# A change to a kernel

A Trainium2 kernel in raw Bass. Each change is traced through the code before it is run; then its result is given, and at the end why.

## The inputs

From the reference program:

~~~python
D_MODEL = 1024
BATCH = 1
SEQ = 256
DEPTH = 1
HG_HEADS = 8
HG_DK = 128
HG_DV = 128
HG_WIDTH = HG_HEADS * HG_DK
HG_VWIDTH = HG_HEADS * HG_DV
HG_CHUNK = 64
NSA_HEADS = 16
NSA_KV = 4
NSA_GROUP = NSA_HEADS // NSA_KV
NSA_DH = 64
NSA_WIDTH = NSA_HEADS * NSA_DH
NSA_KVW = NSA_KV * NSA_DH
CMP_LEN = 32
CMP_STRIDE = 16
CMP_HIDDEN = 256
SEL_BLOCK = 64
SEL_TOPK = 16
WINDOW = 512
Q_BLOCK = 64
ROPE_THETA = 500000.0
ROPE_DIM = NSA_DH // 4
D_FF = 4 * D_MODEL
PLE_DIM = 256
EPS = 1e-6
NEG = -1e30
IN_SIZES = [HG_WIDTH, HG_WIDTH, HG_VWIDTH, HG_VWIDTH,
            NSA_WIDTH, 6 * NSA_KVW, 3 * NSA_HEADS,
            D_MODEL, D_MODEL]
N_IN = int(sum(IN_SIZES))
SPLIT_POINTS = [int(v) for v in np.cumsum(IN_SIZES)[:-1]]
HEAD_DIM = 64
MOBA_HEADS = 8
MOBA_BLOCK = 256
MOBA_TOPK = 3
DSA_HEADS = 8
DSA_MAX_TOPK = 256
IDX_HEADS = 8
IDX_DIM = 64
N_GROUPS = 4
EXPERTS_PER_GROUP = 8
N_EXPERTS = N_GROUPS * EXPERTS_PER_GROUP
EXPERT_TOPK = 2
EXPERT_FF = 512
Q_CHUNK = 128
def setup_inputs(seed=0):
    out = dict(first_inputs(seed))
    for name, value in second_inputs(seed + 1).items():
        if name != "x":
            out[name + "_2"] = value
    return out
def setup_inputs(seed=0):
    import zlib
    import numpy as np
    out = dict(_drawn_inputs(seed))
    spreads = {}
    factors = {'cmp_pe_k': 6.751,
     'g_mix_2': 5.526,
     'g_ffn_2': 2.842,
     'b_group_2': 7.408,
     'b_expert_2': 8.0,
     'g_final_2': 2.839}
    for name, (base, spread) in spreads.items():
        noise = np.random.default_rng([zlib.crc32(name.encode()), seed]).standard_normal(out[name].shape)
        drawn = base * np.exp(spread * noise) if base else spread * noise
        out[name] = jnp.asarray(drawn.astype(out[name].dtype))
    for name, factor in factors.items():
        out[name] = (out[name] * factor).astype(out[name].dtype)
    return out
~~~

## The kernel

This version passes the check below. Parts that the changes do not touch are left out, as marked.

~~~python
import math
from contextlib import ExitStack
import numpy as np
import concourse.bass as bass
from concourse import mybir
TAPS = False
F32 = mybir.dt.float32
I32 = mybir.dt.int32
U32 = mybir.dt.uint32
ALU = mybir.AluOpType
ACT = mybir.ActivationFunctionType
AX = mybir.AxisListType
# ... lines 13 to 42 left out
class Queue:
# ... lines 44 to 52 left out
    def op(self, fn, *tokens):
        self.wait(*tokens)
        self.n += 1
        self.items.append((fn, self.sem))
        return self.now()
    def group(self, fns, *tokens):
        self.wait(*tokens)
        for fn in fns[:-1]:
            self.items.append((fn, None))
        return self.op(fns[-1])
    def dma(self, out, in_, sem, total, *tokens):
        self.wait(*tokens)
        self.items.append((lambda e: e.dma_start(out, in_), (sem, 16)))
        return (sem, total)
    def now(self):
        return (self.sem, self.n) if self.n else None
    def two_ways(self):
        self.saved, self.before, self.items = (self.n, dict(self.reached)), self.items, []
# ... lines 71 to 79 left out
    def emit(self, eng, items):
        for fn, s in items:
            if fn is None:
                eng.wait_ge(s[0], s[1])
# ... lines 84 to 89 left out
def build(nc, A, out):
    ctx = ExitStack()
    with ctx:
        def sb(name, cols, dt=F32, parts=128):
            return ctx.enter_context(nc.sbuf_tensor(name, [parts, cols], dt))
# ... lines 95 to 97 left out
        AR = sb("arena", 14 * 2048)
        def U(i, n=1, off=0):
            return AR[:, i * 2048 + off:i * 2048 + off + int(n * 2048)]
        cst = sb("cst", C_N)
        PS = [ctx.enter_context(nc.psum_tensor(f"ps{i}", [128, 1024], F32)) for i in range(4)]
        s_pe, s_act, s_dve, s_pool = sem("s_pe"), sem("s_act"), sem("s_dve"), sem("s_pool")
        s_slab = [sem(f"s_slab{i}") for i in range(NR + 4)]
        s_c, s_x, s_cols, s_rows, s_w, s_out = (sem(n) for n in ("s_c", "s_x", "s_cols", "s_rows", "s_w", "s_out"))
        s_row2 = sem("s_row2")
        s_late = sem("s_late")
        pe, act, dve, pool, sp = Queue(s_pe), Queue(s_act), Queue(s_dve), Queue(s_pool), Queue(None)
# ... lines 109 to 111 left out
        X = U(0).rearrange("p (m n) -> p m n", m=2)
# ... lines 113 to 118 left out
        rowb = [sb("rowb0", 1024), sb("rowb1", 1024)]
# ... lines 120 to 128 left out
        def slab(src, a, slot=None):
            k = slot
            if slot is None:
                k = order[at_slab["n"] % len(order)]
                at_slab["n"] += 1
            loads[k] += 1
            cc = src.shape[-1]
            dst = ring[k][:, 0:a * cc].rearrange("p (a n) -> p a n", a=a)
            tok = sp.dma(dst, src, s_slab[k], 16 * loads[k], slab_users[k])
            return dst, tok, k
        def done(k, tok):
            slab_users[k] = tok
        w_in = A["w_in"][0].rearrange("(p c) n -> p c n", c=8)
        w_in2 = A["w_in_2"][0].rearrange("(p c) n -> p c n", c=8)
# ... lines 143 to 159 left out
        unit_users = [None] * 4
        at = {"unit": 0}
        kept = set()
        def unit():
            while at["unit"] % 4 in kept:
                at["unit"] += 1
            i = at["unit"] % 4
            at["unit"] += 1
            return PS[i], i
        def mm(out_, l, r, s, e, skip=False):
            return lambda q: q.matmul(out_, l, r, start=s, stop=e, skip_group_check=skip)
        def tr(out_, in_, k=128):
            return lambda q: q.transpose(out_, in_, cst[0:k, C_ID:C_ID + k])
        tapsem = sem("tap")
        taps = []
        def tap(name, ap, *tokens):
            if TAPS:
                taps.append(name)
                o = nc.dram_tensor("tap_" + name, list(ap.shape), F32, kind="ExternalOutput").ap()
                sp.dma(o, ap, tapsem, 0, *tokens)
                for q_ in (pe, act, dve, pool):
                    q_.wait((tapsem, 16 * len(taps)))
        st = sb("stats", 64)
        def rsqrt(v, y, t, tok):
            tok = dve.op(lambda q: q.tensor_scalar(y.bitcast(I32), v.bitcast(I32), -0.5, 1597463007.0, ALU.mult, ALU.add), tok)
            tok = dve.op(lambda q: q.tensor_scalar(v, v, -0.5, None, ALU.mult), tok)
            for _ in range(3):
                tok = dve.op(lambda q: q.tensor_tensor(t, y, y, ALU.mult), tok)
                tok = dve.op(lambda q: q.tensor_tensor(t, t, v, ALU.mult), tok)
                tok = dve.op(lambda q: q.scalar_tensor_tensor(y, t, 1.5, y, ALU.add, ALU.mult), tok)
            return tok
        junk = sb("junk", 1024)
        def column(k):
            return st[:, k:k + 1]
        def rsqrt1(v, y, t, tok):
            tok = dve.op(lambda q: q.tensor_scalar(y.bitcast(I32), v.bitcast(I32), -0.5, 1597463007.0, ALU.mult, ALU.add), tok)
            tok = dve.op(lambda q: q.tensor_scalar(v, v, -0.5, None, ALU.mult), tok)
            for _ in range(3):
                tok = dve.op(lambda q: q.scalar_tensor_tensor(t, y, v, y, ALU.mult, ALU.mult), tok)
                tok = dve.op(lambda q: q.scalar_tensor_tensor(y, t, 1.5, y, ALU.add, ALU.mult), tok)
# ... lines 200 to 257 left out
        def project(W, tok_w, k, lhs, nk, toks, evac, width=512):
            P, i = unit()
            fns = []
            for m in range(2):
                for c in range(nk):
                    fns.append(mm(P[:, m * 512:m * 512 + width], lhs[:, c, m * 128:m * 128 + 128], W[:, c, :], c == 0, c == nk - 1))
            t = pe.group(fns, tok_w, toks, unit_users[i])
            if k is not None:
                done(k, t)
            unit_users[i] = evac(P, t)
            return unit_users[i]
# ... lines 269 to 278 left out
        def halves(src, lhs, nk, toks, evac):
            held = {}
            def step(m):
                if m == 0:
                    held["s"] = slab(src, nk)
                W, tw, k = held["s"]
# ... lines 285 to 291 left out
        def gate_steps(src, Gd, r, got, guard):
            steps = []
            for i in range(2):
                def ev(P, m, t, i=i):
                    a = act.op(lambda q: q.activation(Gd[:, m, i * 512:i * 512 + 512], P, ACT.Sigmoid, scale=column(r + m)), t, guard)
                    got[m].append(a)
                    return a
                steps += halves(src(i), XT, 8, t_u, ev)
            return steps
        def weigh_steps(src, lhs, nk, toks, Gd, got, into=None, total=None):
            steps = []
            for i in range(2):
                def ev(P, m, t, i=i):
                    g = Gd[:, m, i * 512:i * 512 + 512]
                    a = dve.op(lambda q: q.tensor_tensor(g, P, g, ALU.mult), t, got[m])
                    if into is None:
                        total[m].append(a)
                    else:
                        o = into[:, m, i * 512:i * 512 + 512]
                        total[m].append(pool.op(lambda q: q.tensor_tensor(o, o, g, ALU.add), a, total[m]))
                    return a
# ... lines 313 to 329 left out
        def pm(P):
            return P[:, :].rearrange("p (m n) -> p m n", m=2)
        XT = U(1).rearrange("p (c t) -> p c t", c=8)
        SC1, SC1Q, SC2, SC3, SC4 = 32, 34, 36, 38, 40
        t_u = turn(X, XT, cols[:, 0:8], [[t_x, t_c], [t_x, t_c]], t_cols)
# ... lines 335 to 370 left out
        for i in range(2):
            W, tw, k = slab(w_in[:, :, 1024 + i * 512:1536 + i * 512], 8)
# ... lines 373 to 378 left out
        for i in range(2):
            W, tw, k = slab(w_in[:, :, i * 512:i * 512 + 512], 8)
            project_t(W, tw, k, XT, t_u, ev_q(i))
        P, i = unit()
# ... lines 383 to 385 left out
        unit_users[i] = t
# ... lines 387 to 436 left out
        for i in range(2):
            W, tw, k = slab(w_in[:, :, 2048 + i * 512:2560 + i * 512], 8)
# ... lines 439 to 452 left out
        for i in range(2):
            W, tw, k = slab(w_in[:, :, 3072 + i * 512:3584 + i * 512], 8)
# ... lines 455 to 477 left out
        def scaled(dst, r, toks, *more):
            def ev(P, m, t):
                d, c = dst[:, m, :], column(r + m)
                if m:
                    a = act.op(lambda q: q.activation(d, P, ACT.Copy, scale=c), t, list(more))
                else:
                    a = dve.op(lambda q: q.tensor_scalar(d, P, c, None, ALU.mult), t, list(more))
                toks.append(a)
                return a
# ... lines 487 to 497 left out
        for c in range(8):
# ... lines 499 to 511 left out
            if c > 0:
                S = Sst[c % 2]
# ... lines 514 to 569 left out
        GB = U(6).rearrange("p (m n) -> p m n", m=2)
# ... lines 571 to 596 left out
        for n, (off, dst) in {"kc": (0, KCT), "vc": (256, VCT), "ks": (512, KST), "kw": (1024, KWT)}.items():
            kd[n] = []
            for m in range(2):
                src = KV[:, m, off:off + 256].rearrange("p (g d) -> p g d", g=4).unsqueeze(2).broadcast_to([128, 4, 2, 64])
                dm = dup[:, m * 512:m * 512 + 512]
                eng = (pool, dve)[m]
# ... lines 603 to 625 left out
        P, i = unit()
# ... lines 627 to 630 left out
        unit_users[i] = t_gt
# ... lines 632 to 638 left out
        for j, (n, src, wn) in enumerate((("kc", KCT, "cmp_wk1"), ("vc", VCT, "cmp_wv1"))):
# ... lines 640 to 651 left out
            W, tw, k = slab(A[wn][0].rearrange("(l p) n -> p l n", p=128), 16)
# ... lines 653 to 673 left out
        P, i = unit()
# ... lines 675 to 699 left out
        unit_users[i] = t_vcm[-1]
# ... lines 701 to 707 left out
        def attention(m, heads, q_of, k_of, v_of, mask, PT, finish, *tokens):
# ... lines 709 to 714 left out
            def scores():
# ... lines 716 to 726 left out
                for a in range(H):
                    t = act.op(lambda q, a=a: q.activation(S3[:, a, :], S3[:, a, :], ACT.Exp, bias=nm[:, a:a + 1],
                                                           accum_out=su[:, a:a + 1]), t)
                state["e"] = t
            def turned():
                P, i = unit()
                fns = [tr(P[:, (a * (m + 1) + kt) * 128:(a * (m + 1) + kt) * 128 + 128], S3[:, a, kt * 128:kt * 128 + 128])
                       for a in range(H) for kt in range(m + 1)]
                t = pe.group(fns, state["e"], unit_users[i])
                aux[("f", b)] = t
                t = act.op(lambda q: q.activation(PT[b], P[:, :], ACT.Copy), t, aux.get(("p", b)))
                unit_users[i] = t
                state["p"] = t
            def values():
                P, i = unit()
                fns = []
                for a, h in enumerate(heads):
                    for kt in range(m + 1):
                        x = (a * (m + 1) + kt) * 128
                        fns.append(mm(P[:, a * 64:a * 64 + 64], PT[b][:, x:x + 128], v_of(h, kt), kt == 0, kt == m))
                t = pe.group(fns, state["p"], unit_users[i])
# ... lines 748 to 764 left out
        cmask = sb("cmask", 256)
# ... lines 766 to 771 left out
        t_pz = pool.op(lambda q: q.memset(PCs[:, :], 0.0), dve.now(), act.now())
        cn, cs = sb("cn", 16), sb("cs", 16)
        for m in range(2):
            P, i = unit()
            fns = []
            for h in range(16):
                g, pp = h // 4, 64 * (h % 2)
                x = (h % 2) * 512 + (h // 2) * 32
                fns.append(mm(P[:, x:x + 15], QT[pp:pp + 64, h // 2, m * 128:m * 128 + 128],
                              KCM[pp:pp + 64, g * 16:g * 16 + 15], True, True))
            t = pe.group(fns, qt_toks, t_kcm, unit_users[i])
            fill(1)
            A3 = PC3[:, :, 0:15]
            ma = cst[:, C_CMPA + m * 16:C_CMPA + m * 16 + 15].unsqueeze(1).broadcast_to([128, 16, 15])
            mb = cst[:, C_CMPB + m * 16:C_CMPB + m * 16 + 15].unsqueeze(1).broadcast_to([128, 16, 15])
            t0 = [t, t_pz, pe.now()]
            for par in range(2):
                P3 = P[:, par * 512:par * 512 + 256].rearrange("p (h b) -> p h b", h=8)[:, :, 0:15]
                t = dve.op(lambda q, o=A3[:, par:16:2, :], P3=P3, ma=ma: q.tensor_tensor(o, P3, ma[:, 0:8, :], ALU.add), t0)
            t = dve.op(lambda q, A3=A3: q.tensor_reduce(cn[:, :], A3, axis=AX.X, op=ALU.max), t)
            t = dve.op(lambda q, A3=A3: q.tensor_tensor(A3, A3, cn[:, :].unsqueeze(2).broadcast_to([128, 16, 15]), ALU.subtract), t)
            t = act.op(lambda q, A3=A3: q.activation(A3, A3, ACT.Exp), t)
            t = dve.op(lambda q, A3=A3: q.tensor_reduce(cs[:, :], A3, axis=AX.X, op=ALU.add), t)
            t = dve.op(lambda q: q.reciprocal(cs[:, :], cs[:, :]), t)
            t = dve.op(lambda q, m=m: q.tensor_tensor(coef[:, m * 16:m * 16 + 16], cs[:, :], gt3[:, m, 0:16], ALU.mult), t, t_gt)
            t = dve.op(lambda q, A3=A3, mb=mb: q.tensor_tensor(A3, A3, mb, ALU.mult), t)
            pe_t = pe.group([tr(P[:, 512 + g * 128:640 + g * 128], PCs[:, g * 128:g * 128 + 128]) for g in range(4)], t)
            pt = ttmp[:, :]
            t = act.op(lambda q, P=P: q.activation(pt, P[:, 512:1024], ACT.Copy), pe_t, pe.now())
            unit_users[i] = t
            P, i = unit()
            t = pe.group([mm(P[:, g * 256:g * 256 + 256], pt[:, g * 128:g * 128 + 128], VB[:, g * 256:g * 256 + 256], True, True)
                          for g in range(4)], t_vcm, unit_users[i], act.now())
            t = dve.op(lambda q, m=m, P=P: q.tensor_tensor(OB[:, m], P[:, :].rearrange("p (h d) -> p h d", h=16),
                                                           coef[:, m * 16:m * 16 + 16].unsqueeze(2).broadcast_to([128, 16, 64]),
# ... lines 807 to 809 left out
        tap("ocmp", U(11), cmp_t)
        tmpo = sb("tmpo", 512)
        ob_tok = {0: [cmp_t[0]], 1: [cmp_t[1]]}
        csel = sb("csel", 16)
        def fin_nsa(branch):
            def f(m, heads, P, su, t):
                H = len(heads)
                cc = csel[:, 0:H]
                a = dve.op(lambda q: q.reciprocal(cc, su), t, dve.now())
                a = dve.op(lambda q: q.tensor_tensor(cc, cc, gt3[:, m, branch * 16 + heads[0]:branch * 16 + heads[0] + H], ALU.mult), a)
                o = tmpo[:, 0:H * 64].rearrange("p (h d) -> p h d", h=H)
                a = dve.op(lambda q: q.tensor_tensor(o, P[:, 0:H * 64].rearrange("p (h d) -> p h d", h=H),
                                                     cc.unsqueeze(2).broadcast_to([128, H, 64]), ALU.mult), a, pool.now())
                ob = OB[:, m, heads[0]:heads[0] + H]
                ob_tok[m] = [pool.op(lambda q: q.tensor_tensor(ob, ob, o, ALU.add), a, ob_tok[m])]
# ... lines 825 to 828 left out
        fillers += weigh_steps(half_of(pc8(A["w_branch_a"][0])), YAT, 8, t_yat, GA, ga_t, None, mg_t)
# ... lines 830 to 841 left out
        tap("yb", U(11), ob_tok[0], ob_tok[1])
# ... lines 843 to 846 left out
        for step in weigh_steps(half_of(pc8(A["w_branch_b"][0])), YBT, 8, t_ybt, GB, gb_t, GA, mg_t):
            step()
        def wout(wname, M, MTt, mg_):
            t_mt = turn(M, MTt, None, mg_)
            parts, ii = [[], []], []
            for i in range(2):
                W, tw, k = slab(pc8(A[wname][0])[:, :, i * 512:i * 512 + 512], 8)
                def ev(P, t, i=i):
                    for m in range(2):
                        parts[m].append((slice(i * 512, i * 512 + 512), P[:, m * 512:m * 512 + 512], t))
                    return t
                ii.append(at["unit"] % 4)
                project(W, tw, k, MTt, 8, t_mt, ev)
            return parts, ii
        MG = U(10).rearrange("p (m n) -> p m n", m=2)
        MTT = U(4).rearrange("p (c t) -> p c t", c=8)
        parts, ii = wout("w_out", GA, MTT, [mg_t[0], mg_t[1]])
        t_h = norm_add(parts, MG, rowb[0], t_small)
# ... lines 865 to 870 stand in the diff
        ff_toks = []
        for i in range(8):
            W, tw, k = slab(pc8(A["w_up"][0])[:, :, i * 512:i * 512 + 512], 8)
            def ev(P, t, i=i):
                o = U(2, 0.5, i * 1024)
                r = act.op(lambda q: q.activation(o, P[:, :], ACT.Relu), t, pe.now())
# ... lines 877 to 882 stand in the diff
            fns = []
            for c in range(4):
                for m in range(2):
                    for n in range(2):
                        fns.append(mm(PY[m][0][:, n * 512:n * 512 + 512], FF[:, 4 * s_ + c, m * 128:m * 128 + 128],
# ... lines 888 to 918 stand in the diff
                r = act.op(lambda q: q.activation(GB[:, :, i * 512:i * 512 + 512], pm(P), ACT.Sigmoid), t)
# ... lines 920 to 934 stand in the diff
        t_u = turn(X, XT, cols[:, 16:24], t_h)
        t_rs = row_scale(X, SC3, t_h)
        for m in range(2):
# ... lines 938 to 944 stand in the diff
        stg_free = [None, None]
        RT = U(12).rearrange("p (j n) -> p j n", j=4)
        rt_free = [None]
        tT, tV = {}, {}
        nst = 0
        def rope_full(dst, P3, nh, *tokens):
            outs = []
            cb = cst[:, C_C2:C_C2 + 64].rearrange("p (m d) -> p m d", m=2).unsqueeze(2).broadcast_to([128, 2, nh, 32])
            sb_ = cst[:, C_S2:C_S2 + 64].rearrange("p (m d) -> p m d", m=2).unsqueeze(2).broadcast_to([128, 2, nh, 32])
            s4 = P3.rearrange("p m (h d) -> p m h d", d=64)
            d4 = dst.rearrange("p m (h d) -> p m h d", d=64)
            x1, x2 = s4[:, :, :, 0:32], s4[:, :, :, 32:64]
            tt = [RT[:, j, 0:64 * nh].rearrange("p (m h d) -> p m h d", m=2, h=nh) for j in range(4)]
            for o, x, y in ((tt[0], x1, cb), (tt[1], x2, sb_), (tt[2], x1, sb_), (tt[3], x2, cb)):
                a = dve.op(lambda q, o=o, x=x, y=y: q.tensor_tensor(o, x, y, ALU.mult), list(tokens), rt_free[0], t_tab)
            b1 = pool.op(lambda q: q.tensor_tensor(d4[:, :, :, 0:32], tt[0], tt[1], ALU.subtract), a, list(tokens))
            b2 = pool.op(lambda q: q.tensor_tensor(d4[:, :, :, 32:64], tt[2], tt[3], ALU.add))
            rt_free[0] = b2
            return a, b2
        def turn4(n, S, b2):
            T4 = dstT[n].rearrange("p (c t) -> p c t", c=4)
            P2, i2 = unit()
            fns = [tr(P2[:, (m * 4 + c) * 128:(m * 4 + c) * 128 + 128], S[:, m, c * 128:c * 128 + 128]) for m in range(2) for c in range(4)]
            t2 = pe.group(fns, b2, unit_users[i2])
            r = []
            for m in range(2):
                pv = P2[:, m * 512:m * 512 + 512].rearrange("p (c t) -> p c t", c=4)
                sc = 0.125 if n in ("qa", "qb") else 1.0
# ... lines 973 to 981 stand in the diff
                tV[n] = tl
            else:
                b = nst % 2
                nst += 1
                S = STG[b].rearrange("p (m n) -> p m n", m=2)
                hold = {}
                def ev(P, t, S=S, b=b, hold=hold):
                    a, b2 = rope_full(S, pm(P), 8, t, stg_free[b])
                    hold["b2"] = b2
                    return a
                project(W, tw, k, XT, 8, t_u, ev)
                pend.append((n, S, hold["b2"], b))
            while len(pend) > 1 or (pend and j == len(names) - 1):
# ... lines 995 to 1019 stand in the diff
        DM = U(8, 0.25, 1024)
        m8 = sb("m8", 8)
        QI = dstT["qi"].rearrange("p (c t) -> p c t", c=4)
        t_dm = []
        rl_free = [pe.now(), t_u]
        GA2 = U(11).rearrange("p (m n) -> p m n", m=2)
        GB2 = U(10).rearrange("p (m n) -> p m n", m=2)
        ga_t, gb_t, mg_t = [[], []], [[], []], [[], []]
        fillers += gate_steps(lambda i: w_in2[:, :, 3656 + i * 512:4168 + i * 512], GA2, SC3, ga_t, t_u)
        for m in range(2):
            nk = 128 * (m + 1)
            sc = SCO[:, m * 256:m * 256 + nk]
            wk = WRK[:, m * 256:m * 256 + nk]
# ... lines 1033 to 1035 left out
            for h0 in range(0, 8, 8 // (m + 1)):
                H = 8 // (m + 1)
                P, i = unit()
                tp = pe.group([mm(P[:, (a % 2) * 512 + (a // 2) * nk:(a % 2) * 512 + (a // 2) * nk + nk], QI[64 * ((h0 + a) % 2):64 * ((h0 + a) % 2) + 64, (h0 + a) // 2, m * 128:m * 128 + 128],
                                  KIT[64 * ((h0 + a) % 2):64 * ((h0 + a) % 2) + 64, 0:nk], True, True) for a in range(H)],
                              tT["qi"], t_ki, unit_users[i])
                for par in range(2):
                    pv = P[:, par * 512:par * 512 + 512].rearrange("p (h s) -> p h s", h=H // 2)
                    ta = act.op(lambda q, pv=pv, RLV=RLV, h0=h0, H=H, par=par: q.activation(RLV[:, h0 + par:h0 + H:2, :], pv, ACT.Relu),
                                tp, rl_free, dve.now())
                unit_users[i] = ta
                for h in range(h0, h0 + H):
                    w1_ = wi3[:, m, h:h + 1]
                    if h == 0:
                        t = dve.op(lambda q, sc=sc, RLV=RLV, w1_=w1_: q.tensor_scalar(sc, RLV[:, 0, :], w1_, None, ALU.mult), ta, t_wi)
                    else:
                        t = dve.op(lambda q, sc=sc, RLV=RLV, w1_=w1_, h=h: q.scalar_tensor_tensor(sc, RLV[:, h, :], w1_, sc, ALU.mult, ALU.add), ta, t)
            cmk = cmask[:, 128:256] if m == 0 else cmask[:, 0:256]
            t = dve.op(lambda q, wk=wk, sc=sc, cmk=cmk: q.tensor_tensor(wk, sc, cmk, ALU.add), t, t_cm)
# ... lines 1055 to 1059 left out
        fillers += gate_steps(lambda i: w_in2[:, :, 4680 + i * 512:5192 + i * 512], GB2, SC3, gb_t, t_dm)
# ... lines 1061 to 1064 left out
        def fin2(w):
            def f(m, heads, P, su, t):
                H = len(heads)
                cc = csel[:, 0:H]
                a = dve.op(lambda q: q.reciprocal(cc, su), t, dve.now())
                a = dve.op(lambda q: q.tensor_tensor(OO[w][:, m, heads[0]:heads[0] + H], P[:, 0:H * 64].rearrange("p (h d) -> p h d", h=H),
                                                     cc.unsqueeze(2).broadcast_to([128, H, 64]), ALU.mult), a)
# ... lines 1072 to 1075 left out
        for w, (qn, kn, vn) in enumerate((("qa", "ka", "va"), ("qb", "kb", "vb"))):
# ... lines 1077 to 1079 left out
            for m in range(2):
                mask = (cmask[:, 128:256] if m == 0 else cmask[:, 0:256]) if w == 0 else DM[:, m * 256:m * 256 + 128 * (m + 1)]
                for h0 in range(0, 8, 8 // (m + 1)):
                    jobs.append(attention(
# ... lines 1084 to 1087 left out
                        mask, PT2, fin2(w), tT[qn], tT[kn], tV[vn], t_dm if w else t_cm, pe.now()))
        pipeline(jobs, 1)
        tap("o2", U(6), fin_toks)
# ... lines 1091 to 1093 left out
        for w in range(2):
            P, i = unit()
            o2 = OO[w].rearrange("p m h d -> p m (h d)")
            t = pe.group([tr(P[:, (m * 4 + c) * 128:(m * 4 + c) * 128 + 128], o2[:, m, c * 128:c * 128 + 128]) for m in range(2) for c in range(4)],
                         fin_toks, unit_users[i])
            for m in range(2):
                r = act.op(lambda q, w=w, m=m, P=P: q.activation(OT[w][:, :, m * 128:m * 128 + 128],
                                                                P[:, m * 512:m * 512 + 512].rearrange("p (c t) -> p c t", c=4), ACT.Copy), t)
            unit_users[i] = r
            ot.append(r)
            t_ot = [t, act.now()]
        M2T = U(12).rearrange("p (c t) -> p c t", c=8)
        for step in (weigh_steps(half_of(cp4(A["w_proj_a_2"][0])), OT[0], 4, ot, GA2, ga_t, None, mg_t)
                     + weigh_steps(half_of(cp4(A["w_proj_b_2"][0])), OT[1], 4, ot, GB2, gb_t, GA2, mg_t)):
            step()
        pe_proj = pe.now()
# ... lines 1110 to 1113 left out
        GL, EL, GM, GI, EM, EI = small(16), small(64), small(16), small(16), small(16), small(16)
        IX, NG, GE, EE, GS2 = small(16).bitcast(U32), small(8), small(8), small(4), small(4)
        OH = [small(64), small(64)]
        GT = small(64)
# ... lines 1118 to 1123 left out
        for x in range(2):
            t = dve.op(lambda q, x=x: q.tensor_scalar(IO1[:, 32 * x:32 * x + 32], cst[:, C_IOTA:C_IOTA + 32], 1.0 + 32 * x, None, ALU.add), t)
        t_gl = dve.op(lambda q: q.memset(GL, -3e38), t)
        wide = lambda n, e, x=None: slab(A[n][0, e].rearrange("(p c) n -> p c n", c=8), 8, x)
        deep = lambda e, x=None: slab(A["w2_2"][0, e].rearrange("(c p) n -> p c n", p=128), 4, x)
# ... lines 1129 to 1135 left out
        pe_out = pe.now()
        take("w3_2", 0, NR)
        take("w1_2", 1, NR + 1)
        t_h = []
        for m in range(2):
            t_h.append([dve.op(lambda q, m=m, cs=cs, P=P: q.tensor_tensor(X[:, m, cs], P, X[:, m, cs], ALU.add), t) for cs, P, t in parts[m]])
        for x in ii:
            unit_users[x] = t_h
        tap("x2", U(0), t_h)
        t_t = turn(X, XT, cols[:, 24:32], t_h)
        t_rs = row_scale(X, SC4, t_h)
# ... lines 1147 to 1153 left out
        P, i = unit()
        t = pe.group([mm(P[:, m * 512:m * 512 + 36], XT[:, c, m * 128:m * 128 + 128], rw[:, c, :], c == 0, c == 7)
                      for m in range(2) for c in range(8)], t_t, t_small, unit_users[i])
        two = lambda v, n: v.rearrange("p (m n) -> p m n", m=2) if n is None else v.rearrange("p (m n) -> p m n", m=2)[:, :, n:n + 1]
        for a0, a1, o in ((0, 4, GL), (4, 36, EL)):
            for m in range(2):
                w = a1 - a0
                o_ = (GL[:, m * 8:m * 8 + 4], EL[:, m * 32:m * 32 + 32])[o is EL]
                t = dve.op(lambda q, P=P, m=m, o_=o_, a0=a0, a1=a1: q.scalar_tensor_tensor(
                    o_, P[:, m * 512 + a0:m * 512 + a1], column(SC4 + m), routb[:, a0:a1], ALU.mult, ALU.add), t, t_rs, t_gl)
        unit_users[i] = t
# ... lines 1165 to 1170 left out
        t = best(GL, 8, GM, GI, t)
        t = dve.op(lambda q: q.tensor_tensor(two(NG, None), cst[:, C_IOTA:C_IOTA + 4].unsqueeze(1).broadcast_to([128, 2, 4]),
                                             two(GI, 0).broadcast_to([128, 2, 4]), ALU.not_equal), t)
        t = dve.op(lambda q: q.scalar_tensor_tensor(EL.rearrange("p (g e) -> p g e", e=8), NG.unsqueeze(2).broadcast_to([128, 8, 8]), NEG,
                                                    EL.rearrange("p (g e) -> p g e", e=8), ALU.mult, ALU.add), t)
        t = best(EL, 32, EM, EI, t)
        iob = cst[:, C_IOTA:C_IOTA + 32].unsqueeze(1).broadcast_to([128, 2, 32])
        for n in range(2):
            t = dve.op(lambda q, n=n: q.tensor_tensor(two(OH[n], None), iob, two(EI, n).broadcast_to([128, 2, 32]), ALU.is_equal), t)
        t = dve.op(lambda q: q.tensor_tensor(MB, OH[0], OH[1], ALU.add), t)
        P, i = unit()
        t = pe.group([mm(P[:, 0:32], LT, MB[:, 0:32], True, True),
                      mm(P[:, 32:64], ONE, MB[:, 0:32], True, False), mm(P[:, 32:64], LT, MB[:, 32:64], False, True),
                      mm(P[:, 64:96], ONE, MB[:, 0:32], True, False), mm(P[:, 64:96], ONE, MB[:, 32:64], False, True)],
                     t, t_one2, unit_users[i])
        t = dve.op(lambda q, P=P: q.scalar_tensor_tensor(RK, P[:, 0:64], 1.0, MB, ALU.add, ALU.mult), t)
        t_rk = t
# ... lines 1188 to 1210 stand in the diff
        for q_ in (pe, act, dve, pool, sp):
            q_.wait(t_mx)
            q_.two_ways()
        CAP = 64
        def few():
            OUTS = [PS[0], PS[1]]
            banks = [PS[2][:, 0:512], PS[2][:, 512:1024], PS[3][:, 0:512], PS[3][:, 512:1024]]
            bank_users = [unit_users[2], unit_users[2], unit_users[3], unit_users[3]]
            nb = {"n": 0}
            def bank():
                i = nb["n"] % 4
                nb["n"] += 1
                return banks[i], i
            PK = [U(1)[:, j * 256:j * 256 + 256] for j in range(2)]
# ... lines 1225 to 1232 left out
            def of_pair(v, k):
                return v.rearrange("p (m e) -> p m e", m=2)[:, :, 2 * k:2 * k + 2].unsqueeze(3).broadcast_to([128, 2, 2, CAP])
            slot_no = IO1.unsqueeze(1).unsqueeze(1).broadcast_to([128, 2, 2, CAP])
            def gather(k):
# ... lines 1237 to 1239 left out
                t0 = dve.op(lambda q: q.tensor_tensor(PK[b].rearrange("p (m s) -> p m s", m=2), PK[b].rearrange("p (m s) -> p m s", m=2),
                                                      st[:, SC4:SC4 + 2].unsqueeze(2).broadcast_to([128, 2, 128]), ALU.mult), t0)
                for half in range(2):
                    B, i = bank()
                    t = pe.group([mm(B[:, (c % 4) * 128:(c % 4) * 128 + 128], X[:, m, c:1024:8], PK[b][:, m * 128:m * 128 + 128], m == 0, m == 1)
                                  for c in range(4 * half, 4 * half + 4) for m in range(2)], t0, bank_users[i])
                    g = cols[:, 24 + 4 * half:28 + 4 * half].unsqueeze(2).broadcast_to([128, 4, 128])
# ... lines 1247 to 1249 left out
            def up(e):
# ... lines 1251 to 1253 left out
                for j, n in enumerate(("w1_2", "w3_2")):
                    W, tw, k = early.get((n, e)) or wide(n, e)
                    t = pe.group([mm(B[64 * f:64 * f + 64, j * 256:j * 256 + 256], rhs[:, c, :], W[:, c, f * 256:f * 256 + 256], c == 0, c == 7)
                                  for c in range(8) for f in range(2)], tw, xe[e // 2], bank_users[i])
                    done(k, t)
# ... lines 1259 to 1261 left out
            def turn_h(e):
                b = e % 2
                B, i = bank()
                th[e] = pe.group([tr(B[:, j * 128:j * 128 + 128], GH[b][:, j * 128:j * 128 + 128]) for j in range(2)], hid[e], bank_users[i])
                ht[e] = bank_users[i] = act.op(lambda q: q.activation(HT[e % 4], B[:, 0:256], ACT.Copy), th[e], dn.get(e // 2 - 2))
            def gates(k):
                b = k % 2
                pg = PG[b].rearrange("p (m e s) -> p m e s", m=2, e=2)
                t = dve.op(lambda q: q.tensor_tensor(pg, slot_no, of_pair(RK, k), ALU.is_equal), t_rk, t_gates, gtt.get(k - 2))
                t = dve.op(lambda q: q.tensor_tensor(pg, pg, of_pair(GT, k), ALU.mult), t)
                B, i = bank()
                gtt[k] = pe.group([tr(B[:, m * 128:m * 128 + 128], PG[b][:, m * 128:m * 128 + 128]) for m in range(2)], t, bank_users[i])
                gpt[k] = bank_users[i] = act.op(lambda q: q.activation(GPT[b], B[:, 0:256], ACT.Copy), gtt[k], cb.get(k - 2))
            def down(k):
                b = k % 2
                hv = [HT[(2 * k + e) % 4].rearrange("p (j f s) -> p j f s", j=2, f=2) for e in range(2)]
                W = [(early.get(("w2_2", 2 * k + e)) or deep(2 * k + e)) for e in range(2)]
                ys[k] = []
                for n in range(2):
                    B, i = bank()
                    t = pe.group([mm(B[64 * e:64 * e + 64, :], hv[e][:, c % 2, c // 2, :], W[e][0][:, c, n * 512:n * 512 + 512], c == 0, c == 3)
                                  for c in range(4) for e in range(2)], W[0][1], W[1][1], ht[2 * k], ht[2 * k + 1], bank_users[i])
                    r = act.op(lambda q, B=B, n=n: q.activation(YS[b][:, n * 512:n * 512 + 512], B, ACT.Copy), t, cb.get(k - 2))
                    bank_users[i] = r
                    ys[k].append(r)
                done(W[0][2], t)
                done(W[1][2], t)
                dn[k] = t
            def combine(k):
                b = k % 2
                cb[k] = pe.group([mm(OUTS[m][:, n * 512:n * 512 + 512], GPT[b][:, m * 128:m * 128 + 128], YS[b][:, n * 512:n * 512 + 512],
# ... lines 1293 to 1298 stand in the diff
                turn_h(2 * k)
                if k:
                    combine(k - 1)
                gates(k)
                if k + 1 < NE // 2:
                    gather(k + 1)
                    up(2 * k + 2)
                turn_h(2 * k + 1)
                down(k)
            combine(NE // 2 - 1)
            fo = []
            for m in range(2):
                fo.append(dve.op(lambda q, m=m: q.tensor_tensor(X[:, m, :], OUTS[m][:, :], X[:, m, :], ALU.add), cb[NE // 2 - 1]))
            final(X, fo)
        few()
        for q_ in (pe, act, dve, pool, sp):
            q_.other()
        slab_users[:], unit_users[:] = held[0], held[1]
# ... lines 1317 to 1322 stand in the diff
        t_t = turn(M2, XT, cols[:, 24:32], t)
        SI = [U(3, 0.5), U(3, 0.5, 1024)]
        HI = [U(4, 0.5), U(4, 0.5, 1024)]
        hid_tok = {}
        hid_read = {}
        def up(e):
            b = e % 2
            tt = {}
            def ev1(P, t):
                r = act.op(lambda q: q.activation(SI[b], P[:, :], ACT.Silu), t, hid_tok.get(e - 2))
                tt["s"] = r
                return r
            def ev3(P, t):
# ... lines 1336 to 1338 left out
            for n, ev in (("w1_2", ev1), ("w3_2", ev3)):
                W, tw, k = early.get((n, e)) or wide(n, e)
                project_t(W, tw, k, XT, t_t, ev)
        acc_tok = {}
        def down(e):
            b = e % 2
            Hd = HI[b].rearrange("p (c t) -> p c t", c=4)
            W, tw, k = early.get(("w2_2", e)) or deep(e)
            for m in range(2):
                P, i = unit()
                fns = [mm(P[:, n * 512:n * 512 + 512], Hd[:, c, m * 128:m * 128 + 128], W[:, c, n * 512:n * 512 + 512], c == 0, c == 3)
                       for n in range(2) for c in range(4)]
                t = pe.group(fns, tw, hid_tok[e], unit_users[i])
                gcol = GT[:, m * 32 + e:m * 32 + e + 1]
                src = X if e == 0 else ACC
                r = dve.op(lambda q, m=m, P=P, gcol=gcol, src=src: q.scalar_tensor_tensor(ACC[:, m, :], P[:, :], gcol, src[:, m, :], ALU.mult, ALU.add),
                           t, t_gates, acc_tok.get(m))
                acc_tok[m] = r
                unit_users[i] = r
            done(k, t)
# ... lines 1359 to 1365 left out
        if taps:
            sp.wait((tapsem, 16 * len(taps)))
        block = ctx.enter_context(nc.Block())
        @block.sync
        def _(eng):
            sp.run(eng, MX[0:1, 1:2].bitcast(I32), CAP)
        @block.tensor
        def _(eng):
            pe.run(eng, MX[0:1, 1:2].bitcast(I32), CAP)
        @block.scalar
        def _(eng):
            act.run(eng, MX[0:1, 1:2].bitcast(I32), CAP)
        @block.vector
        def _(eng):
            dve.run(eng, MX[0:1, 1:2].bitcast(I32), CAP)
        @block.gpsimd
        def _(eng):
            pool.run(eng, MX[0:1, 1:2].bitcast(I32), CAP)
_INS = ["x", "p", "w_in", "w_branch_a", "w_branch_b", "w_out", "norm_pre_mix", "norm_post_mix", "norm_pre_mlp",
        "norm_post_mlp", "hg_lb_logits", "hg_gnorm", "cmp_wk1", "cmp_wk2", "cmp_wv1", "cmp_wv2", "w_up", "w_down",
        "w_ple", "w_ple_gate", "norm_ple", "g_mix_2", "w_in_2", "w_proj_a_2", "w_proj_b_2", "w_out_2", "g_ffn_2",
        "w_group_2", "b_group_2", "w_expert_2", "b_expert_2", "w1_2", "w3_2", "w2_2", "g_final_2"]
# ... lines 1388 to 1406 left out
~~~

## The check

Each version is built for the chip and then run in the instruction-level simulator with its race detector on. The run must end, and the outputs must be finite and agree with the reference within bounds. A version can fail by a data race, a semaphore race, a deadlock, NaN or inf, wrong values, a read of memory that it has not written, or a refusal by the build. The simulator fills memory that was never written with NaN and refuses most reads of bytes that still belong to an earlier tile.

## Change 1, to the kernel above

~~~diff
--- before.py
+++ after.py
@@ -865,6 +865,15 @@
         for x in ii:
             unit_users[x] = t_h
         tap("h1", U(0), t_h)
+        GB = U(6).rearrange("p (m n) -> p m n", m=2)
+        EP = U(9).rearrange("p (m n) -> p m n", m=2)
+        PP = U(8, 0.25).rearrange("p (m n) -> p m n", m=2)
+        PTT = U(8, 0.25, 512).rearrange("p (c t) -> p c t", c=2)
+        idxw = U(13)[:, 0:576]
+        sp.dma(rowb[0][:, :], A["norm_ple"][0].partition_broadcast(128), s_row2, 0, t_h)
+        sp.dma(PP, A["p"][0, 0].rearrange("(m p) n -> p m n", p=128), s_row2, 0, t_h)
+        sp.dma(idxw[:, :].rearrange("p (c n) -> p c n", c=8), w_in2[:, :, 3584:3656], s_row2, 0, t_h)
+        t_row2 = (s_row2, 48)
         t_v = turn(X, XT, cols[:, 8:16], t_h)
         t_rs = row_scale(X, SC2, t_h)
         FF = U(2, 4).rearrange("p (c t) -> p c t", c=32)
@@ -877,6 +886,14 @@
                 ff_toks.append(pool.op(lambda q: q.tensor_tensor(o, o, o, ALU.mult), r))
                 return r
             project_t(W, tw, k, XT, t_v, ev)
+        P, i = unit()
+        t = pe.group([tr(P[:, (m * 2 + c) * 128:(m * 2 + c) * 128 + 128], PP[:, m, c * 128:c * 128 + 128]) for m in range(2) for c in range(2)],
+                     t_row2, unit_users[i])
+        ptt = []
+        for m in range(2):
+            ptt.append(act.op(lambda q, m=m, P=P: q.activation(PTT[:, :, m * 128:m * 128 + 128],
+                                                              P[:, m * 256:m * 256 + 256].rearrange("p (c t) -> p c t", c=2), ACT.Copy), t))
+        unit_users[i] = ptt[-1]
         PY = [unit(), unit()]
         for s_ in range(8):
             W, tw, k = slab(A["w_down"][0].rearrange("(c p) n -> p c n", p=128)[:, 4 * s_:4 * s_ + 4, :], 4)
@@ -888,31 +905,27 @@
                                       W[:, c, n * 512:n * 512 + 512], s_ == 0 and c == 0, s_ == 7 and c == 3))
             t = pe.group(fns, tw, ff_toks[s_], unit_users[PY[0][1]], unit_users[PY[1][1]])
             done(k, t)
+        for y in PY:
+            kept.add(y[1])
+        W, tw, k = slab(A["w_ple"][0].rearrange("(c p) n -> p c n", p=128), 2)
+        pe_part = []
+        for i in range(2):
+            project(W[:, :, i * 512:i * 512 + 512], tw, None, PTT, 2, ptt, lambda P, t_: pe_part.append((P, (at["unit"] - 1) % 4, t_)))
+        done(k, pe.now())
         parts = [[(slice(n * 512, n * 512 + 512), PY[m][0][:, n * 512:n * 512 + 512], [t, t_rs]) for n in range(2)] for m in range(2)]
         t_h = norm_add(parts, MG, rowb[1], t_small, SC2)
         for m in range(2):
             unit_users[PY[m][1]] = t_h
+            kept.discard(PY[m][1])
+        t_ep = []
+        for i, (P, x, t) in enumerate(pe_part):
+            t_ep.append(act.op(lambda q, P=P, i=i: q.activation(EP[:, :, i * 512:i * 512 + 512], pm(P), ACT.Copy), t))
+            unit_users[x] = t_ep[-1]
         tap("h2", U(0), t_h)
-        for j, n in enumerate(("norm_ple",)):
-            sp.dma(rowb[0][:, :], A[n][0].partition_broadcast(128), s_row2, 0, t_h)
-        sp.dma(rowb[1][:, :], A["g_final_2"].partition_broadcast(128), s_row2, 0, t_h)
-        PP = U(8).rearrange("p (m n) -> p m n", m=2)[:, :, 0:256]
-        sp.dma(PP, A["p"][0, 0].rearrange("(m p) n -> p m n", p=128), s_row2, 0, t_h)
-        idxw = U(13)[:, 0:576]
-        sp.dma(idxw[:, :].rearrange("p (c n) -> p c n", c=8), w_in2[:, :, 3584:3656], s_row2, 0, t_h)
-        t_row2 = (s_row2, 64)
+        sp.dma(rowb[1][:, :], A["g_final_2"].partition_broadcast(128), s_late, 16, t_h)
+        t_row3 = (s_late, 16)
         t_ht = turn(X, XT, None, t_h)
-        GB = U(6).rearrange("p (m n) -> p m n", m=2)
-        PTT = U(12, 0.25).rearrange("p (c t) -> p c t", c=2)
-        P, i = unit()
-        t = pe.group([tr(P[:, (m * 2 + c) * 128:(m * 2 + c) * 128 + 128], PP[:, m, c * 128:c * 128 + 128]) for m in range(2) for c in range(2)],
-                     t_row2, unit_users[i])
-        ptt = []
-        for m in range(2):
-            ptt.append(act.op(lambda q, m=m, P=P: q.activation(PTT[:, :, m * 128:m * 128 + 128],
-                                                              P[:, m * 256:m * 256 + 256].rearrange("p (c t) -> p c t", c=2), ACT.Copy), t))
-        unit_users[i] = ptt[-1]
-        sg = []
+        sg, ee = [], []
         for i in range(2):
             W, tw, k = slab(pc8(A["w_ple_gate"][0])[:, :, i * 512:i * 512 + 512], 8)
             def ev(P, t, i=i):
@@ -920,15 +933,9 @@
                 sg.append(r)
                 return r
             project(W, tw, k, XT, 8, t_ht, ev)
-        W, tw, k = slab(A["w_ple"][0].rearrange("(c p) n -> p c n", p=128), 2)
-        ee = []
-        for i in range(2):
-            def ev(P, t, i=i):
-                s = slice(i * 512, i * 512 + 512)
-                r = dve.op(lambda q: q.tensor_tensor(MG[:, :, s], pm(P), GB[:, :, s], ALU.mult), t, sg)
-                ee.append(r)
-                return r
-            project(W[:, :, i * 512:i * 512 + 512], tw, k, PTT, 2, ptt, ev)
+            s = slice(i * 512, i * 512 + 512)
+            for eng, m in ((dve, 0), (pool, 1)):
+                ee.append(eng.op(lambda q, m=m, s=s: q.tensor_tensor(MG[:, m, s], EP[:, m, s], GB[:, m, s], ALU.mult), sg[i], t_ep, t_h))
         parts = [[(slice(0, 1024), MG[:, m, :], ee)] for m in range(2)]
         t_h = norm_add(parts, MG, rowb[0], t_row2)
         tap("h3", U(0), t_h)
@@ -938,7 +945,8 @@
             for x in (C_C2, C_S2):
                 a = cst[:, x + m * 32:x + m * 32 + 32]
                 t_tab = dve.op(lambda q, a=a, m=m: q.tensor_scalar(a, a, column(SC3 + m), None, ALU.mult), t_rs)
-        names = ("qa", "ka", "va", "qb", "kb", "vb", "qi")
+        names = ("qi", "qa", "ka", "qb", "kb", "va", "vb")
+        place = {"qa": 0, "ka": 1, "va": 2, "qb": 3, "kb": 4, "vb": 5, "qi": 6}
         dstT = {"qa": U(2, 0.5), "ka": U(2, 0.5, 1024), "qb": U(3, 0.5), "kb": U(3, 0.5, 1024), "qi": U(4, 0.5)}
         dstV = {"va": U(5, 0.5), "vb": U(5, 0.5, 1024)}
         STG = [U(9, 0.5), U(9, 0.5, 1024)]
@@ -973,9 +981,23 @@
                 r.append(act.op(lambda q, m=m, pv=pv: q.activation(T4[:, :, m * 128:m * 128 + 128], pv, ACT.Copy, scale=sc), t2, t_u))
             unit_users[i2] = r[-1]
             return r, t2
+        ki = sb("ki", 256)
+        ki3 = ki[:, :].rearrange("p (m n) -> p m n", m=2)
+        wi = sb("wi", 16)
+        wi3 = wi[:, :].rearrange("p (m n) -> p m n", m=2)
+        iw3 = idxw[:, :].rearrange("p (c n) -> p c n", c=8)
+        P, i = unit()
+        t = pe.group([mm(P[:, m * 512:m * 512 + 72], XT[:, c, m * 128:m * 128 + 128], iw3[:, c, :], c == 0, c == 7)
+                      for m in range(2) for c in range(8)], t_row2, unit_users[i])
+        for m in range(2):
+            t_wi = dve.op(lambda q, P=P, m=m: q.tensor_scalar(wi3[:, m, :], P[:, m * 512 + 64:m * 512 + 72], column(SC3 + m), 512.0 ** -0.5,
+                                                              ALU.mult, ALU.mult), t)
+        a, b2 = rope_full(ki3[:, :, 0:64], pm(P)[:, :, 0:64], 1, t)
+        unit_users[i] = a
+        b3 = pool.op(lambda q: q.tensor_copy(ki3[:, :, 64:128], ki3[:, :, 0:64]), b2)
         pend = []
         for j, n in enumerate(names):
-            W, tw, k = slab(w_in2[:, :, j * 512:j * 512 + 512], 8)
+            W, tw, k = slab(w_in2[:, :, place[n] * 512:place[n] * 512 + 512], 8)
             if n in dstV:
                 tl = []
                 project(W, tw, k, XT, 8, t_u, scaled_to(dstV[n].rearrange("p (m n) -> p m n", m=2), SC3, tl, t_u))
@@ -995,25 +1017,12 @@
                 n2, S2_, b2, bb = pend.pop(0)
                 tT[n2], t2 = turn4(n2, S2_, b2)
                 stg_free[bb] = t2
-        ki = sb("ki", 256)
-        ki3 = ki[:, :].rearrange("p (m n) -> p m n", m=2)
-        wi = sb("wi", 16)
-        wi3 = wi[:, :].rearrange("p (m n) -> p m n", m=2)
-        iw3 = idxw[:, :].rearrange("p (c n) -> p c n", c=8)
-        P, i = unit()
-        t = pe.group([mm(P[:, m * 512:m * 512 + 72], XT[:, c, m * 128:m * 128 + 128], iw3[:, c, :], c == 0, c == 7)
-                      for m in range(2) for c in range(8)], t_row2, unit_users[i])
-        for m in range(2):
-            t_wi = dve.op(lambda q, P=P, m=m: q.tensor_scalar(wi3[:, m, :], P[:, m * 512 + 64:m * 512 + 72], column(SC3 + m), 512.0 ** -0.5,
-                                                              ALU.mult, ALU.mult), t)
-        a, b2 = rope_full(ki3[:, :, 0:64], pm(P)[:, :, 0:64], 1, t)
-        unit_users[i] = a
-        b3 = pool.op(lambda q: q.tensor_copy(ki3[:, :, 64:128], ki3[:, :, 0:64]), b2)
-        KIT = U(4, 0.125, 1024)
-        P, i = unit()
-        t = pe.group([tr(P[:, m * 128:m * 128 + 128], ki3[:, m, :]) for m in range(2)], b3, unit_users[i])
-        t_ki = act.op(lambda q, P=P: q.activation(KIT, P[:, 0:256], ACT.Copy), t, t_u)
-        unit_users[i] = t_ki
+            if j == 1:
+                KIT = U(4, 0.125, 1024)
+                P, i = unit()
+                t = pe.group([tr(P[:, m * 128:m * 128 + 128], ki3[:, m, :]) for m in range(2)], b3, unit_users[i])
+                t_ki = act.op(lambda q, P=P: q.activation(KIT, P[:, 0:256], ACT.Copy), t, t_u)
+                unit_users[i] = t_ki
         RL = U(10)
         SCO = U(8, 0.25)
         WRK = U(8, 0.25, 512)
@@ -1188,23 +1197,23 @@
         t = dve.op(lambda q, P=P: q.reduce_max(MX[:, 0:1], P[:, 64:96], axis=AX.X), t)
         unit_users[i] = t
         t_mx = dve.op(lambda q: q.tensor_copy(MX[:, 1:2].bitcast(I32), MX[:, 0:1]), t)
-        t = dve.op(lambda q: q.tensor_tensor(two(GE, None), two(GL, None)[:, :, 0:4], two(GM, 0).broadcast_to([128, 2, 4]), ALU.subtract), t_mx)
-        t = dve.op(lambda q: q.tensor_tensor(two(EE, None), two(EM, None)[:, :, 0:2], two(EM, 0).broadcast_to([128, 2, 2]), ALU.subtract), t)
-        t = act.op(lambda q: q.activation(GE, GE, ACT.Exp), t)
-        t = act.op(lambda q: q.activation(EE, EE, ACT.Exp), t)
-        t = dve.op(lambda q: q.reduce_sum(GS2[:, 0:2], two(GE, None), axis=AX.X), t)
-        t = dve.op(lambda q: q.reduce_sum(GS2[:, 2:4], two(EE, None), axis=AX.X), t)
-        t = dve.op(lambda q: q.tensor_tensor(GS2[:, 0:2], GS2[:, 0:2], GS2[:, 2:4], ALU.mult), t)
-        t = dve.op(lambda q: q.reciprocal(GS2[:, 0:2], GS2[:, 0:2]), t)
-        t = dve.op(lambda q: q.tensor_tensor(two(EE, None), two(EE, None), GS2[:, 0:2].unsqueeze(2).broadcast_to([128, 2, 2]), ALU.mult), t)
-        for n in range(2):
-            t = dve.op(lambda q, n=n: q.tensor_tensor(two(OH[n], None), two(OH[n], None), two(EE, n).broadcast_to([128, 2, 32]), ALU.mult), t)
-        t_gates = dve.op(lambda q: q.tensor_tensor(GT, OH[0], OH[1], ALU.add), t)
-        tap("gates", GT[:, :], t_gates)
+        def weigh_gates():
+            t = dve.op(lambda q: q.tensor_tensor(two(GE, None), two(GL, None)[:, :, 0:4], two(GM, 0).broadcast_to([128, 2, 4]), ALU.subtract), t_mx)
+            t = dve.op(lambda q: q.tensor_tensor(two(EE, None), two(EM, None)[:, :, 0:2], two(EM, 0).broadcast_to([128, 2, 2]), ALU.subtract), t)
+            t = act.op(lambda q: q.activation(GE, GE, ACT.Exp), t)
+            t = act.op(lambda q: q.activation(EE, EE, ACT.Exp), t)
+            t = dve.op(lambda q: q.reduce_sum(GS2[:, 0:2], two(GE, None), axis=AX.X), t)
+            t = dve.op(lambda q: q.reduce_sum(GS2[:, 2:4], two(EE, None), axis=AX.X), t)
+            t = dve.op(lambda q: q.tensor_tensor(GS2[:, 0:2], GS2[:, 0:2], GS2[:, 2:4], ALU.mult), t)
+            t = dve.op(lambda q: q.reciprocal(GS2[:, 0:2], GS2[:, 0:2]), t)
+            t = dve.op(lambda q: q.tensor_tensor(two(EE, None), two(EE, None), GS2[:, 0:2].unsqueeze(2).broadcast_to([128, 2, 2]), ALU.mult), t)
+            for n in range(2):
+                t = dve.op(lambda q, n=n: q.tensor_tensor(two(OH[n], None), two(OH[n], None), two(EE, n).broadcast_to([128, 2, 32]), ALU.mult), t)
+            return dve.op(lambda q: q.tensor_tensor(GT, OH[0], OH[1], ALU.add), t)
         def final(Y, tokens):
             t = row_scale(Y, SC1, tokens)
             for m in range(2):
-                t1_ = dve.op(lambda q, m=m: q.scalar_tensor_tensor(Y[:, m, :], Y[:, m, :], column(SC1 + m), rowb[1][:, :], ALU.mult, ALU.mult), t[m], t_row2)
+                t1_ = dve.op(lambda q, m=m: q.scalar_tensor_tensor(Y[:, m, :], Y[:, m, :], column(SC1 + m), rowb[1][:, :], ALU.mult, ALU.mult), t[m], t_row3)
                 sp.dma(out[0, m * 128:m * 128 + 128, :], Y[:, m, :], s_out, 0, t1_)
             sp.wait((s_out, 32))
         held = (list(slab_users), list(unit_users), dict(at_slab), dict(at), list(loads))
@@ -1293,6 +1302,7 @@
                                      k == 0, k == NE // 2 - 1) for n in range(2) for m in range(2)],
                                  gpt[k], ys[k], unit_users[0], unit_users[1])
             gather(0)
+            t_gates = weigh_gates()
             up(0)
             for k in range(NE // 2):
                 up(2 * k + 1)
@@ -1317,6 +1327,7 @@
         at_slab.update(held[2])
         loads[:] = held[4]
         at.update(held[3])
+        t_gates = weigh_gates()
         ACC = U(2).rearrange("p (m n) -> p m n", m=2)
         M2 = U(2).rearrange("p (m n) -> p m n", m=2)
         t = [dve.op(lambda q, m=m: q.tensor_scalar(M2[:, m, :], X[:, m, :], column(SC4 + m), None, ALU.mult)) for m in range(2)]
~~~

### Trace

Step 1. The hunks, in order.
- Hunk 865: new views GB=U(6), EP=U(9), PP=U(8) columns 0-511, PTT=U(8) columns 512-1023, idxw=U(13). Three DMAs on `s_row2`, with `t_row2 = (s_row2, 48)`.
- Hunk 877: the transposes of PP and their ACT copies move before the down projection.
- Hunk 888: PY units are kept, the w_ple projection moves up, EP is evacuated after norm_add, and rowb[1] is loaded on `s_late`.
- Hunk 920: the product into MG is split between DVE (m=0) and Pool (m=1).
- Hunk 938: `names` is reordered, with `place` for weight columns.
- Hunks 973 and 995: the index projection (ki, wi) moves before the q/k/v loop, and the KIT transpose moves to j == 1.
- Hunk 1188: the gate computation becomes `weigh_gates()`, and `final` waits on `t_row3`.
- Hunks 1293 and 1317: `weigh_gates()` is called in each of the two ways.

Step 2. Early DMAs. rowb[0] is read by `norm_add(parts, MG, rowb[0], t_small)`, which returns t_h, and all three DMAs wait on t_h. The next printed norm uses rowb[1], so the new rowb[0] contents survive until the third norm. The increments are 3 x 16 = 48, so a wait at 48 needs all three. PP is 2 x 256 = 512 columns, PTT is 2 x 256 = 512 columns starting at 512, and they are disjoint. FF is U(2,4), covering units 2 to 5, so units 6, 8, 9 and 13 are clear of it. Whether a ring slot lies in U(13) is in left-out lines.

Step 3. Units around PY. Let a be the unit of the PP transposes. They wait on `t_row2`, and `unit_users[a] = ptt[-1]`. PY takes a+1 and a+2, then both are kept. The first w_ple project takes a+3. The second takes a+4, which is a mod 4, and waits for ptt[-1]. The lambda evaluates `(at["unit"] - 1) % 4` after project's own unit() call, so x is right. It returns None, so `unit_users[i]` is None for a while. No printed unit() call falls before `unit_users[x] = t_ep[-1]`, although norm_add's body is left out. The variable t still names the last w_down group when parts is formed. `done(k, pe.now())` covers both groups. This place is sound as printed.

Step 4. SP order. The DMAs waiting on t_h stand before the w_up slabs, and that t_h depends only on earlier slabs. The rowb[1] DMA waits on the second t_h, which needs w_down, already issued. There is no cycle. `t_row3 = (s_late, 16)` matches one increment; no other use of s_late is printed, and left-out lines could hold one.

Step 5. MG product. EP is written by ACT and GB by ACT. Each product waits `sg[i], t_ep, t_h`; t_h covers MG's previous use in norm_add. Pool's operands MG, EP and GB are all in SBUF, so the Pool rule against PSUM is respected. ee holds all four tokens and goes into parts. The lambdas bind m and s by default arguments. Nothing is open there.

Step 6. Names. The old order gave qa 0, ka 1, va 2, qb 3, kb 4, vb 5, qi 6, and `place` has exactly those values. The slab for qi therefore reads columns 3072-3583. Staging U(9) was EP, whose readers finish before h3. KIT is at U(4) columns 1024-1279 and qi at columns 0-1023, which are disjoint.

Step 7. The index projection now comes first after `t_u = turn(X, XT, cols[:, 16:24], t_h)`. Its operands are XT and iw3:
`t = pe.group([mm(P[:, m * 512:m * 512 + 72], XT[:, c, m * 128:m * 128 + 128], iw3[:, c, :], ...` with tokens `t_row2, unit_users[i]`.
Does anything make PE wait for XT to be written? Formerly the loop's `project(W, tw, k, XT, 8, t_u, ...)` had already put a wait for t_u in the PE stream, and the index group stood behind it. In the new version every such project follows the index group.
The tokens present must be tested. t_row2 covers rowb[0], PP and idxw, and was already waited on by PE at the PP transposes. It says nothing about XT.

Step 8. Now unit_users[i]. After the w_ple projects, the counter is a+5. The t_ht turn has 16 blocks of 128 columns, or 2048 columns, which is two units: a+5 and a+6. The two gate projects take a+7 and a+8. The t_u turn takes a+9 and a+10. The index group takes a+11, which is the same unit as a+7, whose user is the sigmoid of gate half 0. That sigmoid precedes h3, so the wait is met long before the new XT is copied out. turn's body is left out; if it took one unit per 512 columns, it would use four, and unit_users[i] would cover only its first part, not all of XT.

Step 9. Could a PE instruction between turn and the index group carry the wait? The printed lines are row_scale into SC3, the DVE scaling of the tables, names, views, definitions of rope_full and turn4, then ki and wi allocations. No fill() and no PE operation is printed. The turn's own transposes wait for X and free PSUM; they cannot wait for their own later evacuations. PE program order places the matmuls after the transposes only, while XT is written by another engine's copies out of PSUM. The Trainium skill's architecture page states that engines run in parallel and are ordered only through semaphores. So PE's read of XT and the evacuation's write of XT are unordered.

Step 10. The DVE side of the moved group. `column(SC3 + m)` is written under t_rs, and the t_tab operations on DVE waited for t_rs earlier on the same queue, so this wait stands. rope_full takes t and t_tab. b3 follows b2, and the KIT transpose waits on b3. These are closed.

Step 11. Gates. `t_gates = weigh_gates()` inside few() binds few's local, which the nested gates(k) sees when called after the assignment. The wide path assigns its own in build before down(e). weigh_gates starts from t_mx. RK was made from MB before OH is overwritten. Both arms compute GT themselves, after the state has been restored for the second one.

Step 12. Weighing. The one firm fault is the missing t_u on the index projection. It exists in every run, because PE reaches the group with no wait on the XT copies. The race detector would report it before wrong values in ki or wi are compared. The left-out uses of s_late and the ring layout are lesser doubts. The forecast is a data race on XT between PE's read and the evacuation's write.

Verdict before the run: it fails with a data race (chance of passing: 7 in 100).

### Result

The version failed with a data race.

~~~text
RaceCondition: Single-core race (core 0)
READ(arena) without proper synchronization with prior op WRITE(arena) which is DVE instruction #346, but this READ is only synchronized with DVE instructions through #345.
Prior Instruction I-9383 : DVE TensorTensor wait:S[s_pe]>=151 out=[dt.float32@arena_set+2048:[[28672, 128], [256, 8], [1, 128]]] in=[dt.float32@ps2_set:[[1024, 128], [1, 1024]], dt.float32@cols_set+16:[[32, 128], [1, 8], [0, 128]]] op=AluOpType.mult  update:S[s_dve]++1
Current Instruction I-2430 :  PE Matmult wait:S[s_act]>=162 out=[dt.float32@ps0_set:[[1024, 128], [1, 72]]] in=[dt.float32@arena_set+26624:[[28672, 128], [1, 72]], dt.float32@arena_set+2048:[[28672, 128], [1, 128]]] start_tensor_calc=True stop_tensor_calc=False tile_size=(128, 128) tile_position=(0, 0) 
~~~

## Trying a fix

Steps 7 to 9 found this fault. DVE #346 writes XT at arena_set+2048; PE I-2430 reads it for ps0, waiting only on s_act >= 162 and covered through DVE #345. The moved index group must itself wait on `t_u`.

~~~diff
--- before.py
+++ after.py
@@ -989,5 +989,5 @@
         P, i = unit()
         t = pe.group([mm(P[:, m * 512:m * 512 + 72], XT[:, c, m * 128:m * 128 + 128], iw3[:, c, :], c == 0, c == 7)
-                      for m in range(2) for c in range(8)], t_row2, unit_users[i])
+                      for m in range(2) for c in range(8)], t_u, t_row2, unit_users[i])
         for m in range(2):
             t_wi = dve.op(lambda q, P=P, m=m: q.tensor_scalar(wi3[:, m, :], P[:, m * 512 + 64:m * 512 + 72], column(SC3 + m), 512.0 ** -0.5,
~~~

The token t_u is what every projection of this XT already waits on, so both halves of XT are ordered before the index matmuls. The turn's copies wait on earlier PE work only, so no cycle can arise. The wait adds no increment and no space. What remains is a fault hidden behind this one: an unprinted use of s_late would upset the count of 16, or a ring slot might overlap units 8, 9 or 13. Passing is likely. Chance of passing: 88 in 100.

The patched version passed the check.

The run confirms that `t_u` in the index group's tokens closes the race; the patched version was not run on a chip. The patch cures the fault and keeps every hunk of the change, giving up only the unsafe overlap. The hunks were not run one by one. In the forecast, "wait on earlier PE work only" is a guess, since `turn`'s body is left out; the message shows one copy's wait, `S[s_pe]>=151`.

## Why change 1 failed

Formerly `project(W, tw, k, XT, 8, t_u, ...)` for the seven names preceded this group and put the `t_u` wait into the PE stream. The same matmul lines were protected by that order alone. The deciding rule is in the Trainium skill's architecture overview: engines run in parallel and only semaphores order them. On a chip, PE could therefore multiply stale or half-written XT into `ki` and `wi` (not run).

The trace in hindsight. The trace's forecast of a data race was right. Steps 7 and 9 decided it: `t_row2, unit_users[i]` says nothing of XT, and no printed PE wait lies between.

Step 8's count also holds. It left `turn`'s body open; the message shows one instruction reading all 1024 columns of ps2 for one token half, which fits two units per turn. The units ps2 and ps0 fit a+9 and a+11.

Steps 2 and 4 left the ring in U(13) and other `s_late` uses unseen. The patched version keeps `idxw` in U(13) and `(s_late, 16)` with their DMAs where the change put them, and the check objects to neither.

To carry over. When a PE group is moved ahead of the groups that used to precede it, list the waits those groups put in the PE stream, and check that the moved group's own tokens, together with the waits that still stand before it in the stream, cover the writer of each operand, not only its DMA and its PSUM unit.
